# A change to a kernel

A Trainium2 kernel in Tile. Each change is traced through the code before it is run; then its result is given, and at the end why.

## The inputs

From the reference program:

~~~python
D_MODEL = 2048
BATCH = 1
SEQ = 256
DEPTH = 2
GRID_W = 64
CTX_LEN = 256
N_EVEN = (DEPTH + 1) // 2
N_ODD = DEPTH // 2
POOL_WINDOWS = (2, 4, 8, 16)
N_POOL = 4
POOL_W = D_MODEL // 2
POOL_GROUP = POOL_W // N_POOL
RWKV_W = D_MODEL // 2
RWKV_HEAD = 64
RWKV_HEADS = RWKV_W // RWKV_HEAD
LORA_W = 64
GN_EPS = 64e-5
ATT_HEADS = 16
HEAD_DIM = D_MODEL // ATT_HEADS
KV_HEADS = 4
GROUP = ATT_HEADS // KV_HEADS
ATT_W = ATT_HEADS * HEAD_DIM
KV_W = KV_HEADS * HEAD_DIM
AXIS_DIM = HEAD_DIM // 2
ROPE_THETA = 10000.0
Q_BLOCK = 128
EV_GATE_W = POOL_W + RWKV_W
EV_IN = POOL_W + 3 * RWKV_W + 4 * LORA_W + EV_GATE_W
EV_SPLITS = (POOL_W, POOL_W + RWKV_W, POOL_W + 2 * RWKV_W, POOL_W + 3 * RWKV_W,
             POOL_W + 3 * RWKV_W + 2 * LORA_W, POOL_W + 3 * RWKV_W + 4 * LORA_W)
OD_IN = ATT_W + 2 * KV_W + ATT_W
DEEPNORM_ALPHA = (2 * DEPTH) ** 0.25
DEEPNORM_BETA = (8 * DEPTH) ** -0.25
DEPTH_2 = 1
N_MEM = 256
D_MIX = D_MODEL
GROUP_W = D_MIX // 4
GLA_HEADS = 4
def setup_inputs(seed=0):
    out = dict(first_inputs(seed))
    for name, value in second_inputs(seed + 1).items():
        if name != "x":
            out[name + "_2"] = value
    return out
def setup_inputs(seed=0):
    import zlib
    import numpy as np
    out = dict(_drawn_inputs(seed))
    spreads = {}
    factors = {'c_ctx': 2.729,
     'mod_b': 8.0,
     'pool_scale': 8.0,
     'rw_mu_lora': 4.712,
     'rw_w2': 8.0,
     'rw_a0': 8.0,
     'rw_k_k': 8.0,
     'rw_k_a': 7.379,
     'rw_gn_g': 8.0,
     'rw_gn_b': 8.0,
     'q_norm_g': 8.0,
     'k_norm_g': 8.0,
     'gla_gk_b_2': 5.535,
     'gla_norm_g_2': 8.0,
     'hy_ffn_b1_2': 8.0,
     'hy_ffn_b2_2': 7.44,
     'hy_sin_freq_2': 8.0,
     'grp_norm_g_2': 4.238,
     'mem_norm_g_2': 8.0,
     'final_norm_g_2': 2.741}
    for name, (base, spread) in spreads.items():
        noise = np.random.default_rng([zlib.crc32(name.encode()), seed]).standard_normal(out[name].shape)
        drawn = base * np.exp(spread * noise) if base else spread * noise
        out[name] = __import__('jax').numpy.asarray(drawn.astype(out[name].dtype))
    for name, factor in factors.items():
        out[name] = (out[name] * factor).astype(out[name].dtype)
    return out
~~~

## The kernel

This version passes the check below. Parts that the changes do not touch are left out, as marked.

~~~python
import contextlib
import math
import numpy as np
import concourse.bass as bass
import concourse.tile as tile
from concourse import mybir
from concourse.bass import ds, ts
F32 = mybir.dt.float32
F32R = mybir.dt.float32r
F16 = mybir.dt.float16
BF16 = mybir.dt.bfloat16
AF = mybir.ActivationFunctionType
# ... lines 13 to 16 left out
MUL, ADD, SUB, MAX, MIN = ALU.mult, ALU.add, ALU.subtract, ALU.max, ALU.min
P = 128
# ... lines 19 to 21 left out
CH = 64
NCH = 8
# ... lines 24 to 42 left out
def _consts():
# ... lines 44 to 47 left out
    blk = (i[:, None] // 64 == i[None, :] // 64).astype(f)
# ... lines 49 to 67 left out
    out["k128"] = np.ascontiguousarray(np.concatenate([ident, blk] + m2 + lv, 1))
# ... lines 69 to 79 left out
    cs, sn = [], []
    for a in (row, col):
        ang = a[:, None] * fr
        cs += [np.cos(ang), np.cos(ang)]
        sn += [-np.sin(ang), np.sin(ang)]
    out["krope"] = np.stack([np.concatenate(cs, 1), np.concatenate(sn, 1)]).astype(f)
# ... lines 86 to 107 left out
    tt = n / 256.0
    ff = np.linspace(1e-4, 15, 16)
    ang = 2 * np.pi * tt[:, None] * ff[None]
    out["kfeat"] = np.ascontiguousarray(np.concatenate([tt[:, None], np.cos(ang), -np.sin(ang)], 1).T).astype(f)
    out["ktime"] = np.ascontiguousarray(-tt.reshape(2, 128).T).astype(f)
# ... lines 113 to 118 left out
class _K:
    hs = [slice(0, 64), slice(64, 128)]
    osd = [slice(64, 128), slice(0, 64)]
    def __init__(s, tc, I, O, dbg):
        s.tc, s.nc, s.I, s.O, s.dbg = tc, tc.nc, I, O, dbg
    def T(s, tag, shape, dt=F32, bufs=1):
        return s.pool.tile(list(shape), dt, tag=tag, name=tag, bufs=bufs)
    def PS(s, tag, shape=(128, 512), dt=F32):
        return s.psum.tile(list(shape), dt, tag=tag, name=tag, bufs=s.psb[tag])
    def big(s, tag):
        out = _L()
        out.pairs = [s.T("%s%d" % (tag, j), [P, 2, 2, 256], F32R) for j in range(8)]
        out += [pr[:, i] for pr in out.pairs for i in range(2)]
        return out
    def big0(s, tag):
        out = _L()
        out.pairs = [s.T("%s%d" % (tag, j), [P, 2, 512], F32R) for j in range(8)]
        out += [pr[:, i] for pr in out.pairs for i in range(2)]
# ... lines 137 to 140 left out
    def load(s, src, k, c):
        raw = s.T("raw", [P, k, c], bufs=s.nraw)
# ... lines 143 to 148 left out
    def wsplit(s, raw, k, c):
        nc = s.nc
        hi = s.T("whi", [P, k, c], F32R, bufs=s.nhi)
        lo = s.T("wlo", [P, k, c], F32R, bufs=s.nhi)
# ... lines 153 to 179 left out
    def setup(s):
# ... lines 181 to 185 left out
        s.blk = kc[:, 128:256]
# ... lines 187 to 246 left out
    def masks(s):
        nc, I = s.nc, s.I
        kf = s.T("BK", [P, 14 * 64])
# ... lines 250 to 256 left out
        ps = s.PS("sc")
# ... lines 258 to 279 left out
        ps = s.PS("sc")
# ... lines 281 to 286 left out
    def mod(s, l, j0, j1, ahead=1, ring=None):
        nc, I = s.nc, s.I
        lst = [(j, kc) for j in range(j0, j1) for kc in range(8)]
        got = {}
        def load(i):
            if i < len(lst) and i not in got:
                j, kc = lst[i]
                raw = s.T("raw", [P, 2, 512], bufs=s.nraw) if ring is None else ring[i % 8]
# ... lines 295 to 329 left out
    def l0_rows(s):
# ... lines 331 to 333 left out
        tags += [(t, 1024) for t in ("S0", "S1", "BK", "TW")]
# ... lines 335 to 374 left out
    def l0_lora(s):
# ... lines 376 to 378 left out
        for w in range(2):
# ... lines 380 to 382 left out
            for d in range(2):
                rows, x = s.hs[d], s.T(("kk", "kp")[d], [P, 512])
                s.shift(x, raw, d, s.par("mul", w)[rows], s.par("mul", w, s.PM)[rows], rows, s.hs[0])
# ... lines 386 to 391 left out
        raws, got = {}, {}
# ... lines 393 to 418 left out
        s.have_rkv = p
    def l0_raw(s, p):
        nc, out = s.nc, []
        for w, tag in enumerate(("r0", "k0", "v0")):
            t = s.T(tag, [P, 2, 258])
            nc.vector.memset(t[:, :, 0:1], 0.0)
            nc.vector.memset(t[:, :, 257:258], 0.0)
            nc.sync.dma_start(t[:, :, 1:257], s.rkvT[p][w].rearrange("p (a b) -> p a b", a=2))
            out.append(t)
        return out
    def silu_gate(s, f, i):
        nc = s.nc
        acc = s.PS("acc")
        yield from s.atoms(i, s.AH, s.AL, acc)
        sg = s.T("ev", [P, 512])
        nc.scalar.copy(sg, acc)
        nc.scalar.dma_start(s.sgT[f], sg)
        s.have_gate.add(f)
    def cat_out(s, f, src, scale):
        nc = s.nc
        sg = s.T("sg", [P, 512])
        nc.sync.dma_start(sg, s.sgT[f])
        th = s.T("rn", [P, 512])
        nc.scalar.activation(th, sg, AF.Tanh, scale=0.5)
        nc.vector.scalar_tensor_tensor(sg, th, 1.0, sg, ADD, MUL)
        if scale is not None:
            nc.vector.tensor_scalar(src, src, scale, None, MUL)
        s3 = sg.rearrange("p (a b) -> p a b", a=2)
        nc.vector.scalar_tensor_tensor(s3, src, 0.5, s3, MUL, MUL)
        if f < 15:
            nc.scalar.dma_start(s.catT[f], sg)
        s.cat_last = sg
        s.dump("cat", sg, lambda o: o[f])
    def l0_pool(s, g, i):
        nc, I = s.nc, s.I
        w = 2 << g
        inv = s.T("inv", [P, 256])
        nc.scalar.dma_start(inv, I["kinv"][g:g + 1, :].broadcast_to([P, 256]))
        s.pw = s.T("pw", [P, 2, 256])
        nc.scalar.dma_start(s.pw, I["pool_w"][0, g].rearrange("(k p) c -> p k c", p=P))
        s.pooled = []
        LP = 8
        for h in range(2):
            acc = s.PS("acc")
            yield from s.atoms(i + 2 * h, s.AH, s.AL, acc)
            u = s.T("pu", [P, 2, 256 + 2 * LP])
            nc.vector.memset(u[:, :, 0:LP], 0.0)
            nc.vector.memset(u[:, :, LP + 256:], 0.0)
            nc.scalar.copy(u[:, :, LP:LP + 256], acc.rearrange("p (a b) -> p a b", a=2))
            cur = s.T(("pv0", "cat")[h], [P, 2, 256 + 2 * LP])
            n, L = 1, 256 + 2 * LP
            while n < w:
                src = u if n == 1 else cur
                nc.vector.tensor_add(cur[:, :, 0:L - n], src[:, :, 0:L - n], src[:, :, n:L])
                n, L = 2 * n, L - n
            o = cur[:, :, LP - w // 2:LP - w // 2 + 256]
            nc.vector.tensor_tensor(o, o, inv[:, None, :].broadcast_to([P, 2, 256]), MUL)
            nc.vector.tensor_sub(o, o, u[:, :, LP:LP + 256])
            s.pooled.append(o)
    def l0_poolmix(s, g):
        nc = s.nc
        assert 2 * g in s.have_gate and 2 * g + 1 in s.have_gate
        v = lambda t: t.rearrange("p (a b) -> p a b", a=2)
        for h in range(2):
            ps = s.PS("acc")
            for k in range(2):
                nc.tensor.matmul(v(ps), s.pw[:, k, h * 128:(h + 1) * 128], s.pooled[k], start=k == 0, stop=k == 1)
                yield 0.86
            t = s.pooled[0] if h else v(s.T("ev", [P, 512]))
            nc.scalar.copy(t, v(ps))
            s.cat_out(2 * g + h, t, s.par("ps", 2 * g + h))
    def wkv_prep(s, u):
        nc, I, p, d = s.nc, s.I, u.p, u.d
        c2 = 0.5 * CDEC
        NC, C = NCH, CH
        v3 = lambda t: t.rearrange("p (c t) -> p c t", c=NC)
        w2 = s.T("w2", [P, 2, 128])
        for w, nm in enumerate(("rw_w2", "rw_a2")):
            for rows in s.hs:
                nc.scalar.dma_start(w2[rows, w], I[nm][0, d, :, p * 128:(p + 1) * 128])
# ... lines 499 to 504 stand in the diff
            s.shift(o, u.raw[n], d, s.par("mu", i), s.par("mu", i, s.PM))
            yield
        L = s.T("ss", [P, 512])
        A = s.T("aa", [P, 512])
        for w, (o, nm) in enumerate(((L, "w0"), (A, "a0"))):
# ... lines 510 to 516 stand in the diff
        nc.scalar.activation(KK, K, AF.Copy, scale=s.par("kk", p))
        sq = s.T("tb", [P, 512])
        nc.scalar.activation(sq, KK, AF.Square)
        nc.vector.tensor_scalar(L, L, 1.0, None, ADD)
        yield
        S2 = L
        rv = (lambda t: t) if d == 0 else (lambda t: t[:, ::-1])
        nc.vector.tensor_tensor_scan(rv(S2), s.rm, rv(L), 0.0, MUL, ADD)
        yield
        ps = s.PS("sc")
        nc.tensor.matmul(ps, s.blk, sq, start=True, stop=True)
        rn = s.T("rn", [P, 512])
        nc.scalar.activation(rn, ps, AF.Ln, bias=s.eps[:, 0:1])
        W65 = s.T("w65", [P, NC, 65])
        Wi = s.T("wi", [P, 512])
        if d == 0:
            nc.vector.memset(W65[:, :, 0:1], 1.0)
            Wc, Wp, We = W65[:, :, 1:65], W65[:, :, 0:64], W65[:, :, 64:65]
        else:
            nc.vector.memset(W65[:, :, 64:65], 1.0)
            Wc, Wp, We = W65[:, :, 0:64], W65[:, :, 1:65], W65[:, :, 0:1]
        nc.scalar.activation(rn, rn, AF.Exp, scale=-0.5)
        nc.scalar.activation(Wc, v3(S2), AF.Exp, scale=-c2)
        nc.scalar.activation(Wi, S2, AF.Exp, scale=c2)
        m = s.T("tb", [P, 512])
        nc.scalar.activation(m, A, AF.Identity, scale=s.par("ka", p, s.PH), bias=s.par("ka", p, s.PHM))
        yield
        KP = s.T("kp", [P, 512])
        nc.vector.tensor_tensor(KP, K, m, MUL)
        yield
        rk = s.T("tb", [P, 512])
        nc.vector.scalar_tensor_tensor(rk, R, s.par("rk", p), KP, MUL, MUL)
        yield
        nc.vector.tensor_tensor(KK, KK, rn, MUL)
        yield
        nc.vector.scalar_tensor_tensor(A, A, 1.0, KK, ADD, MUL)
        yield
        ps = s.PS("sc")
        nc.tensor.matmul(ps, s.blk, rk, start=True, stop=True)
        nc.vector.tensor_tensor(u.OUT, ps, V, MUL)
        yield
        BK = s.T("BK", [P, NC, 2, C])
        nc.vector.scalar_tensor_tensor(BK[:, :, 0, :], v3(A), -0.5, v3(Wi), MUL, MUL)
        yield
        nc.vector.tensor_tensor(BK[:, :, 1, :], v3(KP), v3(Wi), MUL)
        u.We = s.T("We", [P, NC, 1], bufs=2)
        nc.vector.tensor_copy(u.We, We)
        u.KK, u.R, u.V, u.W, u.BK = KK, R, V, (Wc, Wp, We), BK
        u.prepared = True
    def wkv_half(s, u, g):
        nc, d, hs, osd = s.nc, u.d, s.hs, s.osd
        C, cs = CH, slice(4 * g, 4 * g + 4)
        tt = nc.vector.tensor_tensor
# ... lines 570 to 585 stand in the diff
        mk = s.m2[d]
        b64 = lambda a: a[:, None, :].broadcast_to([64, 4, a.shape[1]])
        b4 = lambda a: a[:, None, :].broadcast_to([P, 4, C])
        pss = []
# ... lines 590 to 596 stand in the diff
        AT16 = s.T("at16", [P, 4, C], F16)
# ... lines 598 to 605 stand in the diff
                for h in range(2):
                    nc.tensor.matmul(ps[hs[h], c], l(hs[h], c), r(hs[h], c), start=True, stop=True)
            return ps
        T16, Y16, X16 = (s.T(t, [P, 4, C], F16) for t in ("t16", "y16", "x16"))
        T32, Y32 = s.T("T32", [P, 4, C]), s.T("Y32%d" % g, [P, 4, C])
        ps = units(lambda r, c: AT16[r, c], lambda r, c: s.id16[r])
        tt(T16, ps, b4(s.lv[d][0]), MUL)
        tt(Y16, AT16, b4(s.lvT[d]), MUL)
        yield 1
        for l in range(1, 6):
            px = units(lambda r, c: AT16[r, c], lambda r, c: T16[r, c])
            tt(X16, px, b4(s.lv[d][l]), MUL)
            if l == 1:
# ... lines 619 to 634 stand in the diff
            py = units(lambda r, c: X16[r, c], lambda r, c: Y16[r, c])
            tt(Y16 if l < 5 else Y32, py, Y16, ADD)
            yield 1
        for it in range(2):
            dt = F16 if it == 0 else BF16
            Yc, E = s.T("y16", [P, 4, C], dt), s.T("x16", [P, 4, C], dt)
            pe = units(lambda r, c: AT[r, c], lambda r, c: T32[r, c])
            nc.scalar.copy(Yc, Y32)
            tt(E, pe, b4(s.id64), ADD)
            yield 1
            if it == 0:
                pt = units(lambda r, c: Yc[r, c], lambda r, c: E[r, c])
                tt(T32, pt, T32, ADD)
            py = units(lambda r, c: E[r, c], lambda r, c: Yc[r, c])
            tt(Y32, py, Y32, ADD)
            yield 1
        u.Y[g] = Y32
    def wkv_chain(s, u, g):
        nc, d, hs = s.nc, u.d, s.hs
        C = CH
        STK, UV, ZV, BT, AB = u.h[g]
# ... lines 656 to 690 stand in the diff
        ps = s.PS("sc")
        nc.tensor.matmul(ps, s.blk, YS, start=True, stop=True)
        nc.vector.scalar_tensor_tensor(YS, ps, -1.0 / 64, YS, MUL, ADD)
        sq = s.T("sq", [P, 512])
        nc.scalar.activation(sq, YS, AF.Square)
        for _ in range(6):
            yield
        ps = s.PS("sc")
        nc.tensor.matmul(ps, s.blk, sq, start=True, stop=True)
        nc.scalar.activation(sq, ps, AF.Ln, bias=s.eps[:, 1:2], scale=1.0 / 64)
        yield
        nc.scalar.activation(sq, sq, AF.Exp, scale=-0.5)
        yield
        nc.vector.tensor_tensor(YS, YS, sq, MUL)
        nc.scalar.activation(YS, YS, AF.Identity, scale=s.par("gng", d * 8 + p), bias=s.par("gnb", d * 8 + p))
        yield
        nc.vector.tensor_tensor(OUT, OUT, YS, ADD)
        if d == 0:
            s.fwd = OUT
        else:
            nc.vector.tensor_tensor(OUT, OUT, s.fwd, ADD)
            assert 8 + p in s.have_gate
            s.cat_out(8 + p, OUT.rearrange("p (a b) -> p a b", a=2), None)
    def l0(s):
        s.nsplit = 2
        s.l0_body()
        s.nsplit = 1
    def l0_body(s):
        nc, W = s.nc, s.I["ev_w_in"][0]
        dt = lambda n, sh: s.dpool.tile(sh, F32, tag=n, name=n)
        s.catT, s.sgT = [[dt("%s%d" % (n, f), [P, 512]) for f in range(16)] for n in ("catT", "sgT")]
        s.rkvT = [[dt("rkv%d_%d" % (p, w), [P, 512]) for w in range(3)] for p in range(8)]
        srcs, jobs = [], []
        s.have_rkv, s.have_gate = -1, set()
        def need(cols):
            i = len(srcs)
            for c in cols:
                for k in range(2):
                    srcs.append((W[k * 1024:(k + 1) * 1024, c:c + 128].rearrange("(k p) c -> p k c", p=P), 8, 128))
            return i
        def rkv(p):
            jobs.append(s.l0_rkv(p, need([1024 * (w + 1) + 128 * p for w in range(3)])))
        def gate(f):
            jobs.append(s.silu_gate(f, need([4352 + 128 * f])))
        def pool(g):
            jobs.append(s.l0_pool(g, need([256 * g, 256 * g + 128])))
        rkv(0)
        for p in range(8):
            if p < 7:
                rkv(p + 1)
            if p in (2, 4, 6):
                jobs.append(s.l0_poolmix(p // 2 - 1))
            gate(8 + p)
            if p < 7:
                gate(p)
            if p in (1, 3, 5):
                pool(p // 2)
            if p == 6:
                gate(7)
                pool(3)
        jobs.append(s.l0_poolmix(3))
        mods = [s.mod(0, 8, 12), s.mod(1, 0, 12)]
        s.wget = s.stream(srcs)
        def filler():
            side, n = (x for m in mods for x in m), 0
            for job in jobs:
                for c in job:
                    yield c
                    n += 1
                    if n % 44 % 4 == 0 and n % 44 < 9 * 4:
                        yield next(side, 0.0)
            for c in side:
                yield c
        F = filler()
        left = [45 * 16 * 0.64 + 16 * 0.86 + 16 * (8 * 0.3 + 0.9)]
        credit = [0.0]
        def fill(t):
            nonlocal F
            credit[0] += t
            while credit[0] > 0.0:
# ... lines 771 to 779 left out
        def prep(n):
# ... lines 781 to 785 left out
            u = _U(p, d, s.raw, s.T("op", [P, 512], bufs=3))
            u.h, u.Y = [None, None], [None, None]
# ... lines 788 to 820 left out
        for n in range(16):
            nxt, pg = prep(n + 1) if n < 15 else (None, iter(()))
# ... lines 823 to 828 left out
            merge(s.wkv_half(nxt, 0) if nxt else None, s.wkv_chain(cur, 1), [])
            rg = [s.wkv_read(cur)]
            cur = nxt
# ... lines 832 to 850 left out
    def toT(s, rows, dst, scale, bias, banks=("sc",)):
        nc = s.nc
        for k in range(0, 16, 2):
# ... lines 854 to 862 left out
            else:
# ... lines 864 to 869 left out
                pr = dst.pairs[k // 2]
                nc.scalar.copy(pr[:, :, 0], tmp)
                nc.vector.tensor_sub(pr[:, :, 1], tmp, pr[:, :, 0].bitcast(F32))
# ... lines 873 to 878 left out
    def l0_cat(s):
        nc = s.nc
        if not hasattr(s, "CATH"):
            s.CATH, s.CATL = s.big0("A"), s.big0("B")
            for k in range(0, 14, 2):
                raw = s.T("raw", [P, 2, 512], bufs=s.nraw)
# ... lines 885 to 890 left out
        raw = s.T("raw", [P, 512], bufs=s.nraw)
# ... lines 892 to 895 left out
    def l0_out_n(s, n, late=None):
# ... lines 897 to 899 left out
        accs = [s.PS(b) for b in (("acc", "acc", "iv", "iv"), ("ch", "yb", "sc", "sc"))[n % 2]]
# ... lines 901 to 918 left out
    def l0_out(s, pre, mem):
        nc, I = s.nc, s.I
        Z = [[], [], [], []]
        for t, tags in enumerate(((("S0", 2), ("S1", 2)), (("BK", 2), ("rs", 1), ("ks", 1)), [(x, 1) for x in ("UV0", "UV1", "ZV0", "ZV1")], [(x, 1) for x in ("BT0", "BT1", "AB0", "AB1")])):
# ... lines 923 to 928 left out
        st = [s.T("bn", [P, 4, 6], bufs=4) for _ in range(4)]
        mv = [s.T("mv", [P, 3], bufs=4) for _ in range(4)]
# ... lines 931 to 965 left out
    def ln_apply(s, rows, st, mv, dve=2):
# ... lines 967 to 969 left out
        nm = s.T("smx", [P, 4], bufs=6)
# ... lines 971 to 976 left out
    def rope_tables(s, g, tc, tsn):
        nc, I = s.nc, s.I
        C, S = s.T(tc, [P, 2, 128]), s.T(tsn, [P, 2, 128])
        nc.scalar.dma_start(C, I["krope"][0].rearrange("(t p) d -> p t d", p=P))
        nc.scalar.dma_start(S, I["krope"][1].rearrange("(t p) d -> p t d", p=P))
# ... lines 982 to 987 left out
        for t in range(2):
            nc.vector.tensor_tensor(C[:, t], C[:, t], gb, MUL)
            nc.vector.tensor_tensor(S[:, t], S[:, t], gs, MUL)
        return C, S
    def rope(s, out, src, C, S, t):
# ... lines 993 to 995 left out
        S4 = S[:, t].rearrange("p (a h d) -> p a h d", h=2, d=32)
# ... lines 997 to 1001 left out
        nc.vector.tensor_tensor(h4(out), h4(src), C[:, t][:, None, :].broadcast_to([P, 4, 128]), MUL)
        nc.vector.tensor_tensor(out, out, b, ADD)
    def head_rstd(s, acc):
# ... lines 1005 to 1007 left out
        r = s.T("sm4", [P, 4], bufs=6)
# ... lines 1009 to 1063 left out
    def l1_q(s, accs, Cq, Sq):
        nc = s.nc
        s.qT = s.T("BK", [P, 4, 256])
# ... lines 1067 to 1106 left out
    def l1_gate(s, f, i):
        nc = s.nc
        acc = s.PS(("yb", "ch")[f % 2])[:, 0:256]
# ... lines 1110 to 1114 left out
    def l1(s):
# ... lines 1116 to 1147 left out
        Cq, Sq = s.rope_tables(I["q_norm_g"], "AT", "T32")
# ... lines 1149 to 1152 left out
        accs = [s.PS(b) for b in ("ch", "yb", "iv", "iv")]
# ... lines 1154 to 1156 left out
        raws = [s.T(tag, [P, 512], bufs=n) for tag, n in (("op", 3), ("op", 3), ("op", 3), ("BH", 1))]
# ... lines 1158 to 1161 left out
        accs = [s.PS(b) for b in ("acc", "acc", "ch", "yb")]
# ... lines 1163 to 1198 left out
    def softmax(s, ps, n, scale):
        nc = s.nc
        sm = s.T("smx", [P, 4], bufs=6)
# ... lines 1202 to 1206 left out
        Pr = s.T("op", [P, n], bufs=3)
# ... lines 1208 to 1211 left out
    def proj_ln(s, idx, CAT, att, iM, iH):
        nc, I = s.nc, s.I
        st = [s.T("bn", [P, 4, 6], bufs=4) for _ in range(2)]
        mv = [s.T("mv", [P, 3], bufs=4) for _ in range(2)]
# ... lines 1216 to 1219 left out
        for n in range(4):
# ... lines 1221 to 1230 left out
            if n == 3:
                macc = [s.PS("ch"), s.PS("yb")]
# ... lines 1233 to 1253 left out
        for i in range(6):
            acc = s.PS(("acc", "acc", "iv", "iv", "ch", "yb")[i])[:, 0:256]
# ... lines 1256 to 1262 left out
    def proj_add(s, W, CAT, nk=KT, g=None, ng=None):
        nc = s.nc
        tk = s.toks(CAT)
        nxt = None
        if ng is not None:
            s.H = s.big("A")
            nxt = s.toT(s.X, s.H, lambda k: s.par("ng", ng + k), None)
        for n in range(4):
            accs = [s.PS(("acc", "iv")[n % 2]) for _ in range(2)]
            for k, _ in enumerate(s.formB(W, n * 512, tk, accs, nk=nk)):
                if nxt is not None and n > 0 and k in (6, 10):
                    next(nxt)
# ... lines 1275 to 1281 left out
        if nxt is not None:
            s.drain(nxt)
    def sq_start(s):
        s.ss = [s.T("sm4", [P, 4], bufs=6) for _ in range(2)]
        warm = s.T("smx", [P, 4], bufs=6)
# ... lines 1287 to 1290 left out
    def rms(s):
        nc = s.nc
        r = s.T("smx", [P, 4], bufs=6)
# ... lines 1294 to 1297 left out
    def rms_row(s):
# ... lines 1299 to 1301 left out
        ps = s.PS("sc")
# ... lines 1303 to 1305 left out
        s.R = s.T("inv", [P, 256])
        nc.scalar.copy(s.R, ps[:, 0:256])
# ... lines 1308 to 1317 left out
    def mem_tiles(s):
        return [s.T(tag, [P, 2, 256], F32R) for tag in ("aa", "wi", "YS", "sq", "pu", "pv0", "pw", "ev", "r0", "k0", "v0", "w65", "m0", "m1", "m2", "m3")]
    def mem_rms(s):
        nc, rows = s.nc, s.mrows
        r = s.T("smx", [P, 4], bufs=6)
        ss = s.T("sm4", [P, 4], bufs=6)
        st = s.T("bn", [P, 4, 6], bufs=4)
# ... lines 1325 to 1330 left out
        mv = s.T("mv", [P, 3], bufs=4)
# ... lines 1332 to 1355 left out
    def mem_k(s, f):
        nc = s.nc
        acc = s.PS("acc")
        for q in range(2):
            hi, lo = s.wget(2 * f + q)
            for k in range(8):
# ... lines 1362 to 1365 left out
                if q == 1 and k == 7:
                    o = s.T("op", [P, 256], bufs=3)
# ... lines 1368 to 1386 left out
    def v_out(s, n, accs):
        for t in range(2):
            o = s.T("op", [P, 512], bufs=3)
# ... lines 1390 to 1443 left out
    def hy_filters(s):
        nc, I = s.nc, s.I
        pr = s.T("hyp", [64, 4])
        for i, n in enumerate(("hy_ffn_b1_2", "hy_ffn_b2_2", "hy_sin_freq_2")):
            nc.gpsimd.dma_start(pr[:, i:i + 1], I[n].rearrange("o f -> f o"))
# ... lines 1449 to 1456 left out
        for l, (w, x, b) in enumerate(((w1[0:33], ft, 0), (w2, None, 1))):
            ps = s.PS("ch")
            nc.tensor.matmul(ps[0:64, 0:256], w, x if l == 0 else hh[0], start=True, stop=True)
            h = s.T("T32" if l == 0 else "Y320", [64, 256])
            nc.vector.tensor_scalar(h, ps[0:64, 0:256], pr[:, b:b + 1], pr[:, 2:3], ADD, MUL)
# ... lines 1462 to 1468 left out
        for o in range(2):
            hs = []
            for d in range(2):
# ... lines 1472 to 1477 left out
                h = s.T(("BK", "TW")[d], [P, 2, 512])
# ... lines 1479 to 1485 left out
                hs.append(h)
            tiles = []
            for m in range(4):
                ps = s.PS("yb")
                for i in range(4):
                    d, t = i // 2, i % 2
                    nc.tensor.matmul(ps, D[d][:, t, m * 128:(m + 1) * 128], hs[d][:, t], start=i == 0, stop=i == 3)
# ... lines 1493 to 1511 left out
    def group_rms(s, Y, gname, gi, f0):
        nc = s.nc
        ps = s.PS("ch")
        for i in range(4):
            sq = s.T("cat", [P, 256])
            nc.scalar.activation(sq, Y[:, i], AF.Square)
# ... lines 1518 to 1520 left out
        nc.vector.tensor_tensor(Y, Y, r[:, None, :].broadcast_to([P, 4, 256]), MUL)
        for i in range(4):
            g = s.par(gname, gi + i)
            nc.scalar.activation(s.MIX[f0 + i][:, 0], Y[:, i], AF.Copy, scale=g)
            nc.vector.scalar_tensor_tensor(s.MIX[f0 + i][:, 1], Y[:, i], g, s.MIX[f0 + i][:, 0].bitcast(F32), MUL, SUB)
            s.dump("mix", s.MIX[f0 + i][:, 0].bitcast(F32), lambda o: o[f0 + i])
    def hyena(s):
        nc, I = s.nc, s.I
        outs = []
        for b, tag in enumerate(("S0", "S1", "BK")):
            o = s.T(tag, [P, 4, 256])
            for i in range(4):
# ... lines 1533 to 1536 left out
                nc.vector.tensor_tensor(u[:, 1:257], acc, s.R, MUL)
# ... lines 1538 to 1547 left out
        for o in range(2):
            F = []
            for m, tag in enumerate(("rs", "ks", "vs", "YS", "ss")):
# ... lines 1551 to 1585 left out
    def fnet(s):
# ... lines 1587 to 1592 left out
        Y = s.T("S1", [P, 4, 256])
        for g in range(4):
            acc = s.colsA(1568 + 128 * g)
            u = s.T("pu", [P, 256])
            nc.vector.tensor_tensor(u, acc, s.R, MUL)
# ... lines 1598 to 1606 left out
            nc.scalar.copy(Y[:, g], po[:, 0:256])
        s.group_rms(Y, "gpn", 0, 4)
    def shortconv(s):
        nc = s.nc
        Y = s.T("S0", [P, 4, 256])
        for i in range(4):
            acc = s.colsA(3616 + 512 + 128 * i)
            c = s.T("aa", [P, 256])
            nc.vector.tensor_tensor(c, acc, s.R, MUL)
            nc.vector.tensor_tensor(c, c, s.R, MUL)
# ... lines 1617 to 1621 left out
            s.conv3(Y[:, i], u, "scv", i, 4)
            acc = s.colsA(3616 + 128 * i)
            nc.vector.tensor_tensor(Y[:, i], Y[:, i], acc, MUL)
            nc.vector.tensor_tensor(Y[:, i], Y[:, i], s.R, MUL)
        s.group_rms(Y, "gpn", 8, 12)
    def gla(s):
        nc, I = s.nc, s.I
        hs = [slice(0, 64), slice(64, 128)]
        acc = s.colsA(1536, 32)
        lr = s.T("pu", [32, 256])
        nc.vector.tensor_tensor(lr, acc, s.R[0:32], MUL)
# ... lines 1633 to 1636 left out
        Q, K = s.T("r0", [P, 2, 256]), s.T("k0", [P, 2, 256])
        for t in range(2):
            acc = s.colsA(128 * t)
            nc.vector.scalar_tensor_tensor(Q[:, t], acc, 0.125, s.R, MUL, MUL)
            acc = s.colsA(256 + 128 * t)
            nc.vector.tensor_tensor(K[:, t], acc, s.R, MUL)
# ... lines 1643 to 1647 left out
        SG = s.T("BK", [P, 4, 256])
        for h in range(4):
            acc = s.colsA(1024 + 128 * h)
            nc.vector.tensor_tensor(SG[:, h], acc, s.R, MUL)
# ... lines 1652 to 1657 left out
        qe_tags = {(0, 0): "vs", (0, 1): "YS", (1, 0): "ss", (1, 1): "w65"}
        for d in range(2):
            rv = (lambda a: a) if d == 0 else (lambda a: a[:, ::-1])
            for t in range(2):
# ... lines 1662 to 1697 left out
                dk = s.T("sm4", [P, 4], bufs=6)
                nc.scalar.activation(dk, last.rearrange("p c o -> p (c o)"), AF.Exp)
                mk = s.m2[d][:, 64:128] if d == 0 else s.m2[d][:, 0:64]
                for h in range(2):
                    ps = s.PS("iv", (P, 2, 256))
                    for c in range(4):
                        cs = slice(c * 64, (c + 1) * 64)
                        nc.tensor.matmul(ps[hs[c % 2], c // 2, 0:64], qh[hs[h], 1, cs], qh[hs[h], 0, cs], start=True, stop=True)
                    for q in range(2):
                        dst = PTm[hs[q], 2 * t + h, :, q * 64:(q + 1) * 64]
                        m_ = s.T("cat", [P, 2, 64])
                        nc.vector.tensor_tensor(m_[hs[q]], ps[hs[q], :, 0:64], mk[hs[q], None, :].broadcast_to([64, 2, 64]), MUL)
                        nc.vector.tensor_tensor(dst, dst, m_[hs[q]], ADD)
                SS = s.T(("v0", "sg", "pv0", "sq")[2 * d + t], [P, 3, 128])
                order = [0, 1, 2, 3] if d == 0 else [3, 2, 1, 0]
                for n in range(3):
                    c = order[n]
                    pu = s.PS("yb")
                    for h in range(2):
                        rows = hs[c % 2]
                        nc.tensor.matmul(pu[hs[h], 0:128], kT[rows, c // 2, h * 64:(h + 1) * 64], V[c // 2][rows, (2 * t + h) * 128:(2 * t + h + 1) * 128], start=True, stop=True)
# ... lines 1719 to 1724 left out
        for hd in range(4):
            t, h = hd // 2, hd % 2
            po = s.PS("ch")
            for m in range(2):
# ... lines 1729 to 1735 left out
                for n, (d, c, i) in enumerate(lst):
                    cs = slice(c * 64, (c + 1) * 64)
                    nc.tensor.matmul(po[:, cs], ST[d, t][hs[h], i, :], QE[d, t][hs[h], 0, cs], start=False, stop=n == len(lst) - 1)
# ... lines 1739 to 1751 left out
    def cross(s):
# ... lines 1753 to 1755 left out
        for h in range(4):
# ... lines 1757 to 1763 left out
            v = s.T("BK", [P, 2, 512])
# ... lines 1765 to 1787 left out
    def swiglu(s):
        nc, I = s.nc, s.I
        W = I["w_gate_up_2"][0]
        slots = [("B%d" % j, 2) for j in range(8)] + [("S0", 2), ("S1", 2), ("BK", 2), ("TW", 2)]
        slots += [(t, 1) for t in ("r0", "k0", "v0", "rs", "ks", "vs", "YS", "ss", "w65", "wi", "aa", "kk", "kp", "pu", "pv0", "sq", "sg", "pw", "op", "op", "op", "ev")]
        hid = []
        for tag, n in slots:
            if len(hid) >= 44:
                break
            tl = s.T(tag, [P, n, 2, 256], F32R, bufs=3 if tag == "op" else 1)
            hid += [tl[:, i] for i in range(n)]
        for f in range(44):
# ... lines 1800 to 1805 left out
            nc.vector.tensor_tensor(gt, ag[:, 0:256], s.R, MUL)
# ... lines 1807 to 1811 left out
            nc.vector.tensor_tensor(hh, hh, s.R, MUL)
# ... lines 1813 to 1846 left out
def build(tc, I, O, dbg=False, upto=99):
# ... lines 1848 to 1853 left out
    s.psb = {"acc": 2, "sc": 2, "iv": 2, "ch": 1, "yb": 1}
    with tc.tile_pool(name="sb", bufs=1) as s.pool, tc.tile_pool(name="ps", bufs=1, space=PSUM) as s.psum, \
            tc.tile_pool(name="dr", bufs=1, space=DRAM) as s.dpool:
# ... lines 1857 to 1879 left out
~~~

## The check

Each version is built for the chip and then run in the instruction-level simulator with its race detector on. The run must end, and the outputs must be finite and agree with the reference within bounds. A version can fail by a data race, a semaphore race, a deadlock, NaN or inf, wrong values, a read of memory that it has not written, or a refusal by the build. The simulator fills memory that was never written with NaN and refuses most reads of bytes that still belong to an earlier tile. Tile gives a tile its slot at its first write; tiles of one tag take their slots in the order in which the code first writes them, while other ready work may be reordered; a deadlock over slots is found when the kernel is built.

## Change 1, to the kernel above

~~~diff
--- before.py
+++ after.py
@@ -499,6 +499,7 @@
         wh, wl = s.T("m0", [P, 2, 128], F32R), s.T("m1", [P, 2, 128], F32R)
         nc.scalar.copy(wh, w2)
         nc.vector.tensor_sub(wl[0:64], w2[0:64], wh[0:64].bitcast(F32))
+        nc.gpsimd.memset(wl[64:128].bitcast(F32), 0.0)
         R, K, V = s.T("rs", [P, 512]), s.T("ks", [P, 512]), s.T("vs", [P, 512])
         for n, o in ((1, K), (0, R), (2, V)):
             i = d * 24 + n * 8 + p
@@ -510,7 +511,7 @@
             x = s.lora[w][d]
             ps = s.PS("sc")
             nc.tensor.matmul(ps, wh[:, w], x, start=True, stop=False)
-            nc.tensor.matmul(ps, wl[0:64, w], x[0:64], start=False, stop=True)
+            nc.tensor.matmul(ps, wl[:, w], x, start=False, stop=True)
             nc.scalar.activation(o, ps, AF.Tanh, bias=s.par(nm, d * 8 + p, s.PH), scale=0.5)
         yield
         KK = s.T("kk", [P, 512])
@@ -570,16 +571,18 @@
         v3 = lambda t: t.rearrange("p (c t) -> p c t", c=NCH)
         fl = lambda t: t.rearrange("p c a t -> p c (a t)")
         Wc, Wp, We = u.W
-        STK = s.T("S%d" % g, [P, 2, 4, 2, C])
+        STK = s.T("S%d" % g, [P, 4, 2, 2, C])
         for h in range(2):
-            tt(STK[hs[h], h, :, 0, :], v3(u.KK)[hs[h], cs], Wp[hs[h], cs], MUL)
-            tt(STK[hs[h], h, :, 1, :], v3(u.R)[hs[h], cs], Wc[hs[h], cs], MUL)
+            nc.gpsimd.memset(STK[osd[h], :, :, h], 0.0)
+            tt(STK[hs[h], :, 0, h], v3(u.KK)[hs[h], cs], Wp[hs[h], cs], MUL)
+            tt(STK[hs[h], :, 1, h], v3(u.R)[hs[h], cs], Wc[hs[h], cs], MUL)
         BH = s.T("BH", [P, 4, 2, C])
         tt(fl(BH), fl(u.BK)[:, cs], We[:, cs].broadcast_to([P, 4, 2 * C]), MUL)
-        UV = s.T("UV%d" % g, [P, 2, 4, C])
-        ZV = s.T("ZV%d" % g, [P, 2, 4, C])
-        BT = s.T("BT%d" % g, [P, 2, 4, C])
-        AB = s.T("AB%d" % g, [64, 2, 4, C])
+        UV = s.T("UV%d" % g, [P, 4, 2, C])
+        ZV = s.T("ZV%d" % g, [P, 4, 2, C])
+        BT = s.T("BT%d" % g, [P, 4, 2, C])
+        AB = s.T("AB%d" % g, [P, 4, 2, C])
+        nc.gpsimd.memset(AB[64:128], 0.0)
         u.h[g] = (STK, UV, ZV, BT, AB)
         yield 1
         AT = s.T("AT", [P, 4, C])
@@ -590,7 +593,7 @@
         for h in range(2):
             ps = s.PS("sc", (P, 4, 128))
             for c in range(4):
-                nc.tensor.matmul(ps[:, c], fl(u.BK)[hs[h], 4 * g + c], STK[hs[h], h, c].rearrange("p a t -> p (a t)"), start=True, stop=True)
+                nc.tensor.matmul(ps[:, c].rearrange("p (a t) -> p a t", a=2), fl(u.BK)[:, 4 * g + c], STK[:, c, :, h], start=True, stop=True)
             tt(AT[hs[h]], ps[0:64, :, 0:64], b64(mk[0:64, 0:64]), MUL)
             pss.append(ps)
         tt(AT, AT, b4(s.id64), SUB)
@@ -598,8 +601,9 @@
         nc.scalar.copy(AT16, AT)
         yield 2.5
         for h, ps in enumerate(pss):
-            tt(fl(STK[osd[h], h]), ps[64:128], b64(mk[64:128]), MUL)
-            tt(AB[:, h], ps[0:64, :, 64:128], b64(mk[0:64, 64:128]), MUL)
+            a2 = lambda a: a.rearrange("p c (a t) -> p c a t", a=2)
+            tt(STK[osd[h], :, :, h], a2(ps[64:128]), a2(b64(mk[64:128])), MUL)
+            tt(AB[0:64, :, h], ps[0:64, :, 64:128], b64(mk[0:64, 64:128]), MUL)
         def units(l, r):
             ps = s.PS("iv", (P, 4, C))
             for c in range(4):
@@ -619,16 +623,16 @@
                 ps = s.PS("sc", (P, 4, 128))
                 for c in range(4):
                     nc.tensor.transpose(ps[:, c], fl(BH)[:, c], s.ident)
-                nc.scalar.copy(BT.rearrange("p h c k -> p c h k"), ps.rearrange("p c (h k) -> p c h k", h=2))
+                nc.scalar.copy(fl(BT), ps)
             elif l == 2:
                 ps = s.PS("sc", (P, 2, 128))
                 for c in range(2):
                     nc.tensor.transpose(ps[:, c], u.V[:, (2 * g + c) * 128:(2 * g + c + 1) * 128], s.ident)
                 pv = ps.rearrange("p c (h v) -> p c h v", h=2)
                 for q in range(2):
-                    nc.scalar.copy(UV[64:128, :, q::2, :].rearrange("p h c v -> p c h v"), pv[hs[q]])
+                    nc.scalar.copy(UV[64:128, q::2], pv[hs[q]])
                     for h in range(2):
-                        nc.scalar.copy(ZV[osd[h], h, q::2, :], pv[hs[q], :, h])
+                        nc.scalar.copy(ZV[osd[h], q::2, h, :], pv[hs[q], :, h])
             yield 1
             pt = units(lambda r, c: Y16[r, c], lambda r, c: X16[r, c])
             tt(T16 if l < 5 else T32, pt, T16, ADD)
@@ -656,35 +660,34 @@
         Y32 = u.Y[g]
         order = (0, 1, 2, 3) if d == 0 else (3, 2, 1, 0)
         if g == 0:
-            u.YB = s.PS("yb")
             for h in range(2):
-                nc.vector.memset(ZV[hs[h], h, order[0], :], 0.0)
+                nc.vector.memset(ZV[hs[h], order[0], h, :], 0.0)
+        YB = s.PS("yb", (P, 4, 2, C))
+        fl = lambda t: t.rearrange("p h v -> p (h v)")
         for n, c in enumerate(order):
             pr = s.PS("ch")
-            for h in range(2):
-                nc.tensor.matmul(pr[hs[h], 0:64], STK[:, h, c, 0, :], ZV[:, h, c, :], start=True, stop=True)
-            R1 = s.T("R1", [P, 64], bufs=2)
-            nc.scalar.copy(R1, pr[:, 0:64])
+            nc.tensor.matmul(pr[:, 0:128], fl(STK[:, c, 0]), fl(ZV[:, c]), start=True, stop=True)
+            R1 = s.T("R1", [P, 128])
+            nc.vector.tensor_tensor(R1, pr[:, 0:128], s.blk, MUL)
             yield
-            for h in range(2):
-                nc.tensor.matmul(pr[hs[h], 64:128], Y32[hs[h], c], R1[hs[h]], start=True, stop=True)
-            nc.scalar.copy(UV[0:64, 0, c, :], pr[0:64, 64:128])
-            nc.vector.tensor_copy(UV[0:64, 1, c, :], pr[64:128, 64:128])
+            b = min(c, 2)
+            nc.tensor.matmul(pr[:, 128:256], fl(Y32[:, b:b + 2]), R1, start=True, stop=True)
+            nc.scalar.copy(fl(UV[0:64, c]), pr[hs[c - b], 128:256])
             yield
             if n < 3 or g == 0:
+                nc.tensor.matmul(pr[:, 256:384], fl(BT[:, c]), fl(UV[:, c]), start=True, stop=True)
                 for h in range(2):
-                    nc.tensor.matmul(pr[hs[h], 192:256], BT[:, h, c, :], UV[:, h, c, :], start=True, stop=True)
-                for h in range(2):
-                    nxt = ZV[hs[h], h, order[n + 1], :] if n < 3 else u.h[1][2][hs[h], h, order[0], :]
-                    nc.vector.scalar_tensor_tensor(nxt, ZV[hs[h], h, c, :], u.We[hs[h], 4 * g + c], pr[hs[h], 192:256], MUL, ADD)
-            for h in range(2):
-                o = u.YB[hs[h], (4 * g + c) * C:(4 * g + c + 1) * C]
-                nc.tensor.matmul(o, UV[0:64, h, c, :], AB[:, h, c, :], start=True, stop=False)
-                nc.tensor.matmul(o, ZV[:, h, c, :], STK[:, h, c, 1, :], start=False, stop=True)
+                    nxt = ZV[hs[h], order[n + 1], h, :] if n < 3 else u.h[1][2][hs[h], order[0], h, :]
+                    nc.vector.scalar_tensor_tensor(nxt, ZV[hs[h], c, h, :], u.We[hs[h], 4 * g + c], pr[hs[h], 256 + 64 * h:320 + 64 * h], MUL, ADD)
+            nc.tensor.matmul(fl(YB[:, c]), fl(ZV[:, c]), fl(STK[:, c, 1]), start=True, stop=False)
+            nc.tensor.matmul(fl(YB[:, c]), fl(UV[:, c]), fl(AB[:, c]), start=False, stop=True)
             yield
+        if g == 0:
+            u.YS = s.T("YS", [P, 512])
+        ys = u.YS.rearrange("p (c t) -> p c t", c=8)[:, 4 * g:4 * g + 4]
+        for h in range(2):
+            nc.scalar.copy(ys[hs[h]], YB[hs[h], :, h])
         if g == 1:
-            u.YS = s.T("YS", [P, 512])
-            nc.scalar.copy(u.YS, u.YB)
             s.dump("wkvy%d" % d, u.YS, lambda o: o[u.p])
     def wkv_read(s, u):
         nc, p, d, OUT, YS = s.nc, u.p, u.d, u.OUT, u.YS
~~~

### Trace

1. Hunks in order.
- wkv_prep: `wl[64:128]` gets a gpsimd zero fill, and the second LoRA matmul goes from 64 to 128 contraction rows (tags m1, sc).
- wkv_half start: STK goes from [P,h,c,a,t] to [P,c,a,h,t], with new memsets on `osd[h]`. UV, ZV, BT and AB become [P,c,h,·]. AB grows from 64 to 128 rows, with rows 64:128 zeroed.
- Score matmul: all 128 rows of BK against `STK[:, c, :, h]`.
- Masked writes into STK and AB get new indices.
- BT, UV and ZV copies are reindexed.
- wkv_chain: one 128-wide matmul replaces each head pair. R1 becomes [P,128] with one buffer. YB is one tile per g, and YS is first written at g=0.

2. LoRA. `wh, wl` are [P,2,128] F32R. `wl[0:64]` is written by vector and `wl[64:128].bitcast(F32)` by gpsimd, so every row that `wl[:, w]` reads has a writer. `x` was already read over all rows by the `wh` matmul, so it is fully written. Rows 64:128 add 0 times a finite value, and the sum is as before. Does writing an F32R tile through an F32 view upset the build? Zero needs no rounding, and the output operand has a 4-byte dtype. The Trainium skill does not say whether a builder check looks at the producer's dtype, so a small risk remains.

3. Is STK wholly written before the score matmul? For h=0, rows 0:64 of column h=0 get KK·Wp (a=0) and R·Wc (a=1), and rows 64:128 get zero. For h=1 the halves swap. `STK[:, c, :, h]` is [P,2,64], all defined. The contraction over 128 rows is head h's 64 rows plus BK's other-head rows times 0. BK is finite and written by both BK products in wkv_prep. The output view `ps[:, c]` split as (a t) is [128,2,64], the same 128 columns in the same order. Four chunks fill 512 fp32, one bank, and each is a complete single-matmul group, so a later start only clears bits of finished columns.

4. `tt(STK[osd[h], :, :, h], a2(ps[64:128]), a2(b64(mk[64:128])))`: the destination is [64,4,2,64], the PSUM input splits to the same shape, and the broadcast mask splits its unbroadcast last axis. One PSUM and one SBUF input is legal. It overwrites the zeros, but has every reader of the zeros been traced first? Both h loops finished issuing their matmuls before `yield 2.5`, and the tile's access history orders the write after them. The result equals the old `STK[osd[h], h]`.

5. AB: rows 0:64 come from `ps[0:64,:,64:128]` (a=1), and rows 64:128 are zero. Old and new both need 2048 bytes per partition, and a 64-row tile already reserved those bytes on all partitions. R1 was 2×256 bytes and is now 512. Nothing grows.

6. Copies. BH[:, c] transposed is rows (a t), columns (h k); `fl(BT)` is [P,4,128] with columns (h k), matching ps. For V, the transpose of two chunks gives rows (q, token), and chunk 2c'+q is selected by `q::2`. `UV[64:128, q::2]` is [64,2,2,64], as is `pv[hs[q]]`. `ZV[osd[h], q::2, h, :]` is [64,2,64], as is `pv[hs[q], :, h]`. The axis orders agree.

7. Chain, d=0, g=0, c=0. `ZV[hs[h], 0, h]` is zeroed and the `osd` rows hold V, so ZV[:,0] is full. The `pr[:,0:128]` product is (h t) by (h' v); the diagonal blocks are the old products. Multiplying by `s.blk` (ones where i//64 equals j//64) kills the off-diagonal ones, which are finite, so no NaN arises from the zero.

8. Y32 step: is the `b` trick right? c=0 gives b=0, c-b=0; c=1 gives b=1, 0; c=2 gives b=2, 0; c=3 gives b=2, 1. `fl(Y32[:, b:b+2])` is [P,128] with columns (j,t). Because R1 is block diagonal, row (j,t), column (h,v) equals head h's Y for chunk b+j times its R1. `pr[hs[c - b],128:256]` therefore holds both heads of chunk c; c=3 reads partitions 64:128, columns 128:256. The target `fl(UV[0:64, c])` is [64,128]. The slice 2:4 stays within four chunks. For d=1 the order 3,2,1,0 uses the same values.

9. State: `pr[:,256:384]` = BT[:,c]ᵀ·UV[:,c], (h k) by (h' v). The diagonal is partitions hs[h], columns 256+64h to 320+64h, exactly what the scalar_tensor_tensor reads: 256:320 and 320:384. UV rows 0:64 were just written and rows 64:128 are V. For n=3, g=0 the target is `u.h[1][2][hs[h], order[0], h, :]`, the new layout of that same tile.

10. Do the three regions of `pr` in one bank collide? The PSUM page warns that two engines on one bank and quadrant raise an error; here write, read, write alternate through R1 and UV data dependencies. The third matmul waits for the UV copy, which is the reader of region two. The two vector updates read before `pr` is released, and the next `pr` takes the single ch slot after that. This closes.

11. YB: (P,4,2,64) is 512 fp32, one bank. For c, the ZV·STK matmul has start=True and UV·AB follows with stop=True. A start clears the whole bank's bits, so could chunk c+1's start fall between the two? The next ZV is made from `pr` region three, which needs UV of chunk c, so both may be ready close together. The UV·AB matmul is earlier in the code, and its inputs (UV, and AB zeroed long before) are ready before the next state exists. The next start therefore lands after the group closes. The diagonal `YB[hs[h], :, h]` is the old sum, since AB's zero rows cancel V.

12. YB lifetime: each g copies its tile out by `nc.scalar.copy(ys[hs[h]], YB[hs[h], :, h])`, and g=1 takes the slot afterwards. ys is chunks 4g to 4g+3 of [P,8,64]; the four copies cover all 512 columns on all partitions.

13. YS is now first written at the end of chain g=0. Is the previous unit's YS still needed? `rg = [s.wkv_read(cur)]` is set after the g=1 merge, which receives `[]`, so it is consumed in the left-out lines around the next chain g=0. wkv_read has nine yields and the chain twelve, so stepped alike the reader finishes first. If it lagged, the new first write waits for the old tile's release. The old readers need sc slots, the sq tile, blk, eps, the gng and gnb columns and the old OUT, none of which comes from the new YS or from a later yb tile. No cycle shows in printed lines, though merge itself is left out.

14. Slots of S, UV, ZV, BT and AB: half(nxt,0) runs beside chain(cur,1), after chain(cur,0) has ended its reads of the group-0 tiles. The earlier memsets of S0 and AB0 thus wait on reads already traced. Gpsimd touches only SBUF here, and semaphores between it and vector are Tile's.

15. Weighing. Algebra, shapes, coverage and bank order all close. The riskiest new access is the YS write at g=0 against the previous read, closed by `rg = [s.wkv_read(cur)]` and the `[]` of the preceding merge; second is the F32-view memset of `wl`. The forecast is a pass, with some doubt left for the unseen merge and for a builder check.

Verdict before the run: it passes the check (chance of passing: 82 in 100).

### Result

The version passed the check. It also gave the right result on a Trainium2 chip.

## Why change 1 passed

A near version was refused by the build:

~~~text
AssertionError: matmul: the stationary operand (lhsT) lowers to [[1024, 128], [512, 2], [1, 64]], which must be a [K, M] pattern with exactly one free dimension (got 3 dims including the partition dim); slice or rearrange lhsT so its free dims merge (the compiler back end: "RHS AP can only have one free dimension")
  line 719, in l0: s.l0_body()
  line 826, in l0_body: merge(s.wkv_half(cur, 1), s.wkv_chain(cur, 0), rg + [pg])
  line 809, in merge: b, more = (b, True) if next(b, s) is not s else (None, more)
  line 670, in wkv_chain: nc.tensor.matmul(hv(pr[:, 0:128]), STK[:, :, c, 0, :], ZV[:, :, c, :], start=True, stop=True)
~~~

From that version to this one (the hunks that bear on the fault; 6 others are left out):

~~~diff
--- before.py
+++ after.py
@@ -572,15 +572,15 @@
         fl = lambda t: t.rearrange("p c a t -> p c (a t)")
         Wc, Wp, We = u.W
-        STK = s.T("S%d" % g, [P, 2, 4, 2, C])
+        STK = s.T("S%d" % g, [P, 4, 2, 2, C])
         for h in range(2):
-            nc.gpsimd.memset(STK[osd[h], h], 0.0)
-            tt(STK[hs[h], h, :, 0, :], v3(u.KK)[hs[h], cs], Wp[hs[h], cs], MUL)
-            tt(STK[hs[h], h, :, 1, :], v3(u.R)[hs[h], cs], Wc[hs[h], cs], MUL)
+            nc.gpsimd.memset(STK[osd[h], :, :, h], 0.0)
+            tt(STK[hs[h], :, 0, h], v3(u.KK)[hs[h], cs], Wp[hs[h], cs], MUL)
+            tt(STK[hs[h], :, 1, h], v3(u.R)[hs[h], cs], Wc[hs[h], cs], MUL)
         BH = s.T("BH", [P, 4, 2, C])
         tt(fl(BH), fl(u.BK)[:, cs], We[:, cs].broadcast_to([P, 4, 2 * C]), MUL)
-        UV = s.T("UV%d" % g, [P, 2, 4, C])
-        ZV = s.T("ZV%d" % g, [P, 2, 4, C])
-        BT = s.T("BT%d" % g, [P, 2, 4, C])
-        AB = s.T("AB%d" % g, [P, 2, 4, C])
+        UV = s.T("UV%d" % g, [P, 4, 2, C])
+        ZV = s.T("ZV%d" % g, [P, 4, 2, C])
+        BT = s.T("BT%d" % g, [P, 4, 2, C])
+        AB = s.T("AB%d" % g, [P, 4, 2, C])
         nc.gpsimd.memset(AB[64:128], 0.0)
         u.h[g] = (STK, UV, ZV, BT, AB)
@@ -663,23 +662,24 @@
         if g == 0:
             for h in range(2):
-                nc.vector.memset(ZV[hs[h], h, order[0], :], 0.0)
+                nc.vector.memset(ZV[hs[h], order[0], h, :], 0.0)
         YB = s.PS("yb", (P, 4, 2, C))
-        hv = lambda t: t.rearrange("p (h v) -> p h v", h=2)
+        fl = lambda t: t.rearrange("p h v -> p (h v)")
         for n, c in enumerate(order):
             pr = s.PS("ch")
-            nc.tensor.matmul(hv(pr[:, 0:128]), STK[:, :, c, 0, :], ZV[:, :, c, :], start=True, stop=True)
-            R1 = s.T("R1", [P, 128], bufs=2)
+            nc.tensor.matmul(pr[:, 0:128], fl(STK[:, c, 0]), fl(ZV[:, c]), start=True, stop=True)
+            R1 = s.T("R1", [P, 128])
             nc.vector.tensor_tensor(R1, pr[:, 0:128], s.blk, MUL)
             yield
-            nc.tensor.matmul(pr[:, 128:256], Y32[:, c:c + 2].rearrange("p c t -> p (c t)"), R1, start=True, stop=True)
-            nc.scalar.copy(UV[0:64, :, c, :], hv(pr[0:64, 128:256]))
+            b = min(c, 2)
+            nc.tensor.matmul(pr[:, 128:256], fl(Y32[:, b:b + 2]), R1, start=True, stop=True)
+            nc.scalar.copy(fl(UV[0:64, c]), pr[hs[c - b], 128:256])
             yield
             if n < 3 or g == 0:
-                nc.tensor.matmul(hv(pr[:, 256:384]), BT[:, :, c, :], UV[:, :, c, :], start=True, stop=True)
+                nc.tensor.matmul(pr[:, 256:384], fl(BT[:, c]), fl(UV[:, c]), start=True, stop=True)
                 for h in range(2):
-                    nxt = ZV[hs[h], h, order[n + 1], :] if n < 3 else u.h[1][2][hs[h], h, order[0], :]
-                    nc.vector.scalar_tensor_tensor(nxt, ZV[hs[h], h, c, :], u.We[hs[h], 4 * g + c], pr[hs[h], 256 + 64 * h:320 + 64 * h], MUL, ADD)
-            nc.tensor.matmul(YB[:, c], ZV[:, :, c, :], STK[:, :, c, 1, :], start=True, stop=False)
-            nc.tensor.matmul(YB[:, c], UV[:, :, c, :], AB[:, :, c, :], start=False, stop=True)
+                    nxt = ZV[hs[h], order[n + 1], h, :] if n < 3 else u.h[1][2][hs[h], order[0], h, :]
+                    nc.vector.scalar_tensor_tensor(nxt, ZV[hs[h], c, h, :], u.We[hs[h], 4 * g + c], pr[hs[h], 256 + 64 * h:320 + 64 * h], MUL, ADD)
+            nc.tensor.matmul(fl(YB[:, c]), fl(ZV[:, c]), fl(STK[:, c, 1]), start=True, stop=False)
+            nc.tensor.matmul(fl(YB[:, c]), fl(UV[:, c]), fl(AB[:, c]), start=False, stop=True)
             yield
         if g == 0:
~~~

The easiest place to break is the stationary operand of the merged chain matmuls. One matmul now takes both heads of a chunk. The message states the rule: lhsT must lower to one free dimension.

The near version kept `STK = s.T("S%d" % g, [P, 2, 4, 2, C])` and passed `STK[:, :, c, 0, :]`. Its heads lie 4·2·64 = 512 elements apart, which gives the refused `[[1024, 128], [512, 2], [1, 64]]`.

This version allocates `[P, 4, 2, 2, C]` and passes `fl(STK[:, c, 0])`. Its heads are 64 apart, so they merge into one run of 128. By the code, `fl(BT[:, c])`, `fl(ZV[:, c])`, `fl(UV[:, c])` and `fl(Y32[:, b:b + 2])` merge the same way. The near version's `BT[:, :, c, :]`, `ZV[:, :, c, :]` and `UV[:, :, c, :]` have heads 256 apart and would likely be refused too (not run: the build stopped at STK).

The starting kernel used `STK[:, h, c, 0, :]`, one head of 64 columns, and so never met the rule. `STK[:, c, :, h]` still has two free dimensions, but it is the moving operand, and the build accepted it.

The values hold because `s.blk` clears the cross-head blocks of R1, AB's rows 64:128 are zero, and the reads of `pr[:, 256:384]` and of YB take only diagonal blocks.

The trace in hindsight. The forecast was right. Steps 7 to 9 and 11 carry the algebra, and their numbers recount correctly: partition and column ranges, `c - b` for c=3, and 512 columns in a bank. The gap is the rule that decided the near version. Steps 7, 8, 9 and 11 use merged stationary operands without asking whether they have one free dimension, and step 15 ranks the YS write and the `wl` memset as riskiest instead.

The pass settles step 2's doubt about the F32 view for this memset alone; it does not show whether a builder check looks at the producer's dtype. Step 13 rested on the left-out merge; the message's `merge(s.wkv_half(cur, 1), s.wkv_chain(cur, 0), rg + [pg])` confirms that the reader runs beside chain g=0. Its count of nine and twelve yields is right.

To carry over. When per-head matmuls are merged into one, write out the step and count of each stationary operand's free dimensions and check that they merge into one. If a stationary operand's head step differs from the length of its inner step-1 run, the two dims do not merge: change the tile layout too, as here, or keep one matmul per head, as the starting kernel did.
